# A change to a kernel

A Trainium2 kernel in Tile. Each change is traced through the code before it is run; then its result is given, and at the end why.

## The inputs

From the reference program:

~~~python
D_MODEL = 1024
BATCH = 1
SEQ = 1024
DEPTH = 1
DEC_BATCH = 1
DEC_SEQ = 64
PAST_LEN = 128
CHUNK = 64
SB_HEADS = 8
SB_HEAD_DIM = 128
SB_WIDTH = SB_HEADS * SB_HEAD_DIM
SB_BLOCK = 128
LRU_WIDTH = 1024
LRU_BLOCKS = 8
LRU_BLOCK_DIM = LRU_WIDTH // LRU_BLOCKS
CONV_WIDTH = 4
LRU_C = 8.0
MEM_TOKENS = 256
MEM_HEADS = 4
MEM_HEAD_DIM = 256
MEM_WIDTH = MEM_HEADS * MEM_HEAD_DIM
N_BRANCH = 3
FFN_HIDDEN = -(-8 * D_MODEL // (3 * 256)) * 256
IN_WIDTH = 3 * SB_WIDTH + 2 * LRU_WIDTH + MEM_WIDTH + N_BRANCH * D_MODEL
EPS = 1e-6
kernel_name = "stickbreak_rglru_memxattn_encoder_step"
~~~

The reference program's inputs, by name, type and shape:

~~~text
x_prompt: float32 [1, 1024, 1024]
x_sample: float32 [1, 64, 1024]
mem_prompt: float32 [1, 256, 1024]
cache_sb_k: float32 [1, 1, 8, 128, 128]
cache_sb_v: float32 [1, 1, 8, 128, 128]
state_conv: float32 [1, 1, 3, 1024]
state_lru_h: float32 [1, 1, 1024]
cache_mem_k: float32 [1, 1, 4, 256, 256]
cache_mem_v: float32 [1, 1, 4, 256, 256]
norm_mix_g: float32 [1, 1024]
w_in: float32 [1, 1024, 9216]
b_merge: float32 [1, 3072]
conv_w: float32 [1, 4, 1024]
conv_b: float32 [1, 1024]
lru_wa: float32 [1, 8, 128, 128]
lru_ba: float32 [1, 1024]
lru_wx: float32 [1, 8, 128, 128]
lru_bx: float32 [1, 1024]
lru_a_logit: float32 [1, 1024]
q_norm_g: float32 [1, 256]
k_norm_g: float32 [1, 256]
mem_norm_g: float32 [1, 1024]
w_mem_k: float32 [1, 1024, 1024]
w_mem_v: float32 [1, 1024, 1024]
w_br_sb: float32 [1, 1024, 1024]
w_br_lru: float32 [1, 1024, 1024]
w_br_mem: float32 [1, 1024, 1024]
w_out: float32 [1, 1024, 1024]
norm_ffn_g: float32 [1, 1024]
w_ffn_gate: float32 [1, 1024, 2816]
w_ffn_up: float32 [1, 1024, 2816]
w_ffn_down: float32 [1, 2816, 1024]
~~~

## The kernel

This version passes the check below. Parts that the changes do not touch are left out, as marked.

~~~python
import math
from contextlib import ExitStack
import concourse.bass as bass
import concourse.tile as tile
from concourse import mybir
from concourse._compat import with_exitstack
from concourse.masks import make_identity
F32 = mybir.dt.float32
F32R = mybir.dt.float32r
BF16 = mybir.dt.bfloat16
AF = mybir.ActivationFunctionType
ALU = mybir.AluOpType
PSUM = bass.MemoryType.PSUM
DRAM = bass.MemoryType.DRAM
P = 128
D = 1024
KT = D // P
SEQ = 1024
DSEQ = 64
T = SEQ + DSEQ
NTOK = 9
CH = ((0, 364), (364, 364), (728, 360))
PAST = 128
H = 8
MEM = 256
MH = 4
MHD = 256
# ... lines 28 to 31 left out
CQ, CK, CV, CXL, CGL, CQM, CGATE = 0, 1024, 2048, 3072, 4096, 5120, 6144
LT = 1092
LCH = ((0, 364), (364, 364), (728, 364))
LSEG = ((0, SEQ), (SEQ + 3, DSEQ))
@with_exitstack
def kernel_body(ctx: ExitStack, tc: tile.TileContext, x_prompt, x_sample, mem_prompt, cache_sb_k, cache_sb_v,
                      state_conv, state_lru_h, cache_mem_k, cache_mem_v, norm_mix_g, w_in, b_merge, conv_w, conv_b,
                      lru_wa, lru_ba, lru_wx, lru_bx, lru_a_logit, q_norm_g, k_norm_g, mem_norm_g, w_mem_k, w_mem_v,
                      w_br_sb, w_br_lru, w_br_mem, w_out, norm_ffn_g, w_ffn_gate, w_ffn_up, w_ffn_down,
                      y_prompt, y_sample, o_sbk_p, o_sbv_p, o_conv_p, o_h_p, o_mk, o_mv,
                      o_sbk_s, o_sbv_s, o_conv_s, o_h_s):
    nc = tc.nc
    V, S, G, TE = nc.vector, nc.scalar, nc.gpsimd, nc.tensor
    cst = ctx.enter_context(tc.tile_pool(name="cst", bufs=1))
# ... lines 46 to 51 stand in the diff
        (h_eng or S.copy)(h, src)
        (l_eng or V).tensor_sub(l, src, f32(h))
    def load_raw(src, name):
        k, n = src.shape[0] // P, src.shape[1]
        raw = wpl.tile([P, T], F32, tag="raw", name=name, bufs=RAWB)
        v = raw[:, : k * n].rearrange("p (k n) -> p k n", k=k)
# ... lines 58 to 63 stand in the diff
        wl = wpl.tile([P, KT, P], F32R, tag="wl", name=name + "l")
        split(wh[:, :nk], wl[:, :nk], v, l_eng=l_eng)
        return wh, wl
    def mm3(out, lh, ll, rh, rl, start, stop):
# ... lines 68 to 78 stand in the diff
    def rstd(pool, ss, width, name):
        r = pool.tile(list(ss.shape), F32, tag=name, name=name)
        V.tensor_scalar(r, ss, 1.0 / width, EPS, op0=ALU.mult, op1=ALU.add)
        G.tensor_tensor(r, r, mhalf[: ss.shape[0], : ss.shape[1]], op=ALU.pow)
        return r
    ident = cst.tile([P, P], F32, name="ident")
    make_identity(nc, ident)
    identb = cst.tile([P, P], BF16, name="identb")
    V.tensor_copy(identb, ident)
    mask = cst.tile([P, P], BF16, name="mask")
    G.memset(mask, 0.0)
    G.affine_select(mask, mask, pattern=[[-1, P]], compare_op=ALU.is_gt, fill=MASKED, base=0, channel_multiplier=1)
    ones1 = cst.tile([P, 1], F32, name="ones1")
    V.memset(ones1, 1.0)
    mhalf = cst.tile([P, 16], F32, name="mhalf")
# ... lines 94 to 99 stand in the diff
    PNM, PNF, PNE = 128, 136, 144
    clog = cst.tile([P, 8], F32, name="clog")
    nclog = cst.tile([P, 8], F32, name="nclog")
    with ExitStack() as c1:
        sb = c1.enter_context(tc.tile_pool(name="sb", bufs=2))
# ... lines 105 to 112 stand in the diff
        ptags = ("e", "e", "e", "kvf", "kvf")
        xts = []
        for t in range(NTOK):
            n = P if t < 8 else DSEQ
            xt = sb.tile([P, T], F32, tag=ptags[t % 5], name=f"x{t}", bufs=3 if ptags[t % 5] == "e" else 2)
            nc.sync.dma_start(xt[:n, :D], x_prompt[0, t * P:(t + 1) * P, :] if t < 8 else x_sample[0])
            xts.append((xt, n))
        pt = ps.tile([P, 2, 512], F32, tag="z", name="prt", bufs=2)
        TE.transpose(pt[:, 0, :24], pr2[:24, :], ident[:24, :24])
        V.tensor_copy(prm[:, PNM:], pt[:, 0, :24])
        for g in range(3):
            for t in range(3 * g, 3 * g + 3):
                xt, n = xts[t]
                junk = ps.tile([P, 2, 512], F32, tag="z", name="junk", bufs=2)
                S.activation(junk[:n].rearrange("p a b -> p (a b)"), xt[:n, :D], AF.Square,
                             accum_out=ssx[:n, t:t + 1])
                r = rstd(sb, ssx[:n, t:t + 1], D, "rx")
                V.tensor_scalar(xt[:n, :D], xt[:n, :D], r, None, op0=ALU.mult)
# ... lines 131 to 137 stand in the diff
                gk = prm[:, PNM + k:PNM + k + 1]
                S.activation(Ah[k][:, c0:c0 + w], p[:, :w], AF.Copy, scale=gk)
                V.scalar_tensor_tensor(Al[k][:, c0:c0 + w], p[:, :w], gk, f32(Ah[k][:, c0:c0 + w]),
                                       op0=ALU.mult, op1=ALU.subtract)
        for off, src in ((PB, b_merge[0]), (PCB, conv_b[0]), (PBA, lru_ba[0]), (PBX, lru_bx[0]),
                         (PAL, lru_a_logit[0]), (PSH, state_lru_h[0, 0]), (PQG, q_norm_g[0])):
            v = rows(src)
            nc.scalar.dma_start(pr1[off:off + v.shape[0], :], v)
        nc.scalar.dma_start(pr1[PCW:PCW + 32, :], conv_w[0].rearrange("w (r c) -> (w r) c", c=P))
        nc.scalar.dma_start(pr1[PSC:PSC + 24, :], state_conv[0, 0].rearrange("w (r c) -> (w r) c", c=P))
        pt = ps.tile([P, 512], F32, tag="tr", name="prt1")
        TE.transpose(pt[:, :122], pr1[:122, :], ident[:122, :122])
        V.tensor_copy(prm[:, :122], pt[:, :122])
        aTs_h = sb.tile([P, 2, 256], F32R, name="aTs_h", bufs=1)
        aTs_l = sb.tile([P, 2, 256], F32R, name="aTs_l", bufs=1)
        V.memset(f32(aTs_h), 0.0)
        V.memset(f32(aTs_l), 0.0)
        S.preload_act_table_set("natural_log_exp_and_others")
        X = (Ah, Al)
        inv = 1.0 / math.sqrt(P)
        def sb_proj(h):
            qh = sb.tile([P, T], F32R, tag="qh", name=f"qh{h}")
            ql = sb.tile([P, T], F32R, tag="ql", name=f"ql{h}")
            kh = sb.tile([P, 1280], F32R, tag="kh", name=f"kh{h}")
# ... lines 162 to 175 stand in the diff
                    n = P if g < 2 else DSEQ
                    p = ps.tile([P, 512], F32, tag="tr", name="kvt")
# ... lines 178 to 184 stand in the diff
                                          st.rearrange("p (t d) -> p t d", d=P))
                    else:
                        nc.sync.dma_start(out_s, st[:n, :P])
                    if dst is not None:
                        t0 = 4 * g if g < 2 else 9
                        dh = dst[0][:n, t0:t0 + m, :].rearrange("p t d -> p (t d)")
                        dl = dst[1][:n, t0:t0 + m, :].rearrange("p t d -> p (t d)")
                        split(dh, dl, st[:n, :m * P], l_eng=G)
            kf = sb.tile([P, T], F32, tag="kvf", name=f"kf{h}")
            def k_ev(ci, s, n, p):
                V.tensor_copy(kf[:, s:s + n], p)
                m = min(n, SEQ - s)
                split(kh[:, s:s + m], kl[:, s:s + m], kf[:, s:s + m], l_eng=G)
# ... lines 198 to 204 stand in the diff
            G.memset(f32(kh[:, 1216:]), 0.0)
            G.memset(f32(kl[:, 1216:]), 0.0)
            split(vh[:, 8, :], vl[:, 8, :], past[:, P:2 * P], l_eng=G)
# ... lines 208 to 214 stand in the diff
            ev = e if len(z.shape) == 2 else e.rearrange("p (a b) -> p a b", a=z.shape[1])
            S.activation(ev, z, AF.Abs)
            S.activation(e, e, AF.Exp, scale=-1.0)
            S.activation(e, e, AF.Ln, bias=1.0)
            V.scalar_tensor_tensor(ev, z, 0.0, ev, op0=ALU.max, op1=ALU.add)
            V.tensor_tensor_scan(e[:, ::-1], ones1[:n].to_broadcast([n, L]), e[:, ::-1], 0.0,
                                 op0=ALU.mult, op1=ALU.add)
            V.tensor_sub(ev, z, ev)
            S.activation(e, e, AF.Exp)
        def sb_attn(h, qkv):
            qh, ql, kh, kl, vh, vl = qkv
            def o_out(p, s, n):
                ot = sb.tile([P, 256], F32, tag="ot", name="ot")
                S.copy(ot[:, :n], p[:, :n])
                nc.sync.dma_start(o_scr[0][h][:, s:s + n], ot[:, :n])
            for pr in range(4):
                es = []
                for i in (2 * pr, 2 * pr + 1):
# ... lines 233 to 237 left out
                    for a in range(nh):
                        last = a == nh - 1
                        mm3(z[:, a, :wd], qh[:, d0:d0 + P], ql[:, d0:d0 + P], kh[:, a * wd:(a + 1) * wd],
                            kl[:, a * wd:(a + 1) * wd], True, not last)
                        if last:
# ... lines 243 to 246 left out
                av = ps.tile([P, 512], F32, tag="av", name="av")
                nkb = 2 * pr + 2
                for g0 in range(0, nkb, 4):
# ... lines 250 to 252 left out
                    for half in range(2):
                        n = min(gn, nkb - 1 + half - g0)
                        p = ps.tile([P, 4, P], F32, tag="tr", name="at")
                        for j in range(n):
                            kb = g0 + j
                            TE.transpose(p[:, j, :], es[half][:, kb * P:(kb + 1) * P], ident)
                        cs = slice(half * P, half * P + P)
                        split(ah[:, :n, cs], al[:, :n, cs], p[:, :n, :])
                        if n < gn:
                            G.memset(f32(ah[:, n, cs]), 0.0)
                            G.memset(f32(al[:, n, cs]), 0.0)
                    for j in range(gn):
                        kb = g0 + j
                        mm3(av[:, :256], vh[:, kb, :], vl[:, kb, :], ah[:, j, :], al[:, j, :], kb == 0, kb == nkb - 1)
                o_out(av, pr * 256, 256)
            z = ps.tile([P, 2, 512], F32, tag="z", name="zs", bufs=2)
            zs = z[:DSEQ, 0, :256]
            mm3(zs, qh[:, SEQ:T], ql[:, SEQ:T], kh[:, SEQ:], kl[:, SEQ:], True, False)
            TE.matmul(z[:DSEQ, 0, P:256], identb[:DSEQ, :DSEQ], mask[:DSEQ, :], start=False, stop=True)
            e = sb.tile([P, T], F32, tag="e", name="es", bufs=3)
            break_weights(e[:DSEQ, :256], zs, DSEQ, 256)
            p = ps.tile([P, 512], F32, tag="tr", name="ats")
            TE.transpose(p[:, :DSEQ], e[:DSEQ, :P], ident[:DSEQ, :DSEQ])
            TE.transpose(p[:DSEQ, P:P + DSEQ], e[:DSEQ, P:P + DSEQ], ident[:DSEQ, :DSEQ])
            split(aTs_h[:, 0, :DSEQ], aTs_l[:, 0, :DSEQ], p[:, :DSEQ])
            split(aTs_h[:DSEQ, 1, :DSEQ], aTs_l[:DSEQ, 1, :DSEQ], p[:DSEQ, P:P + DSEQ])
            av = ps.tile([P, 512], F32, tag="av", name="avs")
            mm3(av[:, :256], vh[:, 8, :], vl[:, 8, :], aTs_h[:, 0, :], aTs_l[:, 0, :], True, False)
            mm3(av[:, :256], vh[:DSEQ, 9, :], vl[:DSEQ, 9, :], aTs_h[:DSEQ, 1, :], aTs_l[:DSEQ, 1, :], False, True)
            o_out(av, SEQ, DSEQ)
        cur = sb_proj(0)
        for h in range(H):
            nxt = None
# ... lines 286 to 291 stand in the diff
        ps = c2.enter_context(tc.tile_pool(name="ps2", bufs=1, space=PSUM))
        al = prm[:, PAL:PAL + 8]
        t1 = lp.tile([P, 8], F32, name="sp1", bufs=1)
        t2 = lp.tile([P, 8], F32, name="sp2", bufs=1)
        t3 = lp.tile([P, 8], F32, name="sp3", bufs=1)
        S.activation(t1, al, AF.Abs)
        S.activation(t1, t1, AF.Exp, scale=-1.0)
        V.tensor_scalar(t2, t1, 2.0, None, op0=ALU.add)
# ... lines 300 to 303 left out
        for m in (15, 13, 11, 9, 7, 5, 3, 1):
            V.tensor_mul(t3, t3, t2)
            V.tensor_scalar(t3, t3, 1.0 / m, None, op0=ALU.add)
        V.scalar_tensor_tensor(t1, t1, 2.0, t3, op0=ALU.mult, op1=ALU.mult)
        V.tensor_scalar(t2, al, -1.0, 0.0, op0=ALU.mult, op1=ALU.max)
        V.tensor_add(t1, t1, t2)
        V.tensor_scalar(clog, t1, LRU_C, None, op0=ALU.mult)
        V.tensor_scalar(nclog, t1, -LRU_C, None, op0=ALU.mult)
        gwh, gwl = [], []
        for nm, src in (("wa", lru_wa), ("wx", lru_wx)):
            raw = wpl.tile([P, T], F32, tag="raw", name=nm + "r", bufs=RAWB)
            rv = raw[:, :D].rearrange("p (k n) -> p k n", k=KT)
            nc.sync.dma_start(rv, src[0].rearrange("b p e -> p b e"))
            a = lp.tile([P, KT, P], F32R, name=nm + "h", bufs=1)
            b = lp.tile([P, KT, P], F32R, name=nm + "l", bufs=1)
            split(a, b, rv)
            gwh.append(a)
            gwl.append(b)
        tail = lp.tile([P, 8, KT], F32, name="tail", bufs=1)
        for n in range(KT):
            col = lambda o: prm[:, o + n:o + n + 1]
            xl = lp.tile([P, LT + 3], F32, tag="xl", name=f"xl{n}")
            G.memset(xl[:, 0:3], 0.0)
            G.memset(xl[:, LT + 2:], 0.0)
            G.tensor_copy(xl[:, SEQ + 3:SEQ + 6], prm[:, PSC + n:PSC + 24:8])
            def x_ev(ci, s, m, p):
                a = min(m, SEQ - s)
                V.tensor_copy(xl[:, 3 + s:3 + s + a], p[:, :a])
# ... lines 332 to 338 stand in the diff
            G.memset(gl[:, SEQ:SEQ + 3], 0.0)
            G.memset(gl[:, LT - 1:], 0.0)
            def g_ev(ci, s, m, p):
                a = min(m, SEQ - s)
                S.activation(gl[:, s:s + a], p[:, :a], AF.Gelu_apprx_tanh)
# ... lines 344 to 350 stand in the diff
                V.scalar_tensor_tensor(xc, xl[:, i:i + LT], prm[:, PCW + 8 * i + n:PCW + 8 * i + n + 1], xc,
                                       op0=ALU.mult, op1=ALU.add)
            xh = lp.tile([P, LT], F32R, tag="xh", name=f"xh{n}", bufs=1)
            xr = lp.tile([P, LT], F32R, tag="xr", name=f"xr{n}", bufs=1)
            split(xh, xr, xc)
            rg = lp.tile([P, LT], F32, tag="rg", name=f"rg{n}", bufs=1)
            ig = lp.tile([P, LT], F32, tag="ig", name=f"ig{n}")
            for gi, (dst, bo) in enumerate(((rg, PBA), (ig, PBX))):
                for s, m in LCH:
                    p = ps.tile([P, 512], F32, tag="gt", name="gt", bufs=3)
                    mm3(p[:, :m], gwh[gi][:, n, :], gwl[gi][:, n, :], xh[:, s:s + m], xr[:, s:s + m], True, True)
                    S.activation(dst[:, s:s + m], p[:, :m], AF.Sigmoid, bias=col(bo))
# ... lines 363 to 365 left out
            S.activation(th, rg, AF.Tanh, scale=clog[:, n:n + 1])
            S.activation(aa, rg, AF.Exp, scale=nclog[:, n:n + 1])
            G.tensor_mul(a2, aa, aa)
            G.tensor_mul(ig, ig, xc)
            V.scalar_tensor_tensor(th, a2, 1.0, th, op0=ALU.add, op1=ALU.mult)
            S.activation(th, th, AF.Sqrt)
            V.tensor_mul(th, th, ig)
            hh = lp.tile([P, LT], F32, tag="a2", name=f"hh{n}", bufs=1)
            for gi, (s, m) in enumerate(LSEG):
                init = 0.0 if gi == 0 else col(PSH)
                V.tensor_tensor_scan(hh[:, s:s + m], aa[:, s:s + m], th[:, s:s + m], init, op0=ALU.mult, op1=ALU.add)
                G.tensor_copy(tail[:, 6 + gi, n:n + 1], hh[:, s + m - 1:s + m])
# ... lines 378 to 383 stand in the diff
        V.tensor_copy(to, p[:64, :P])
        for dst, a, b in ((o_conv_p[0, 0].rearrange("w (r c) -> (w r) c", c=P), 0, 24),
                          (o_conv_s[0, 0].rearrange("w (r c) -> (w r) c", c=P), 24, 48),
                          (o_h_p[0, 0].rearrange("(r c) -> r c", c=P), 48, 56),
# ... lines 388 to 395 stand in the diff
            for a in range(2):
# ... lines 397 to 403 stand in the diff
        nc.sync.dma_start(gkr, k_norm_g)
        G.partition_broadcast(gkb, gkr)
        mTh = mk.tile([P, KT, MEM], F32R, name="mTh", bufs=1)
        mTl = mk.tile([P, KT, MEM], F32R, name="mTl", bufs=1)
        mts = []
        for t in range(2):
            mt = mk.tile([P, D], F32, tag="mt", name=f"mt{t}")
            nc.sync.dma_start(mt, mem_prompt[0, t * P:(t + 1) * P, :])
            jk = mk.tile([P, D], F32, tag="jk", name=f"jk{t}", bufs=1)
            ss = mk.tile([P, 1], F32, tag="ss", name="ssm", bufs=4)
            S.activation(jk, mt, AF.Square, accum_out=ss)
            r = rstd(mk, ss, D, "rm")
            V.tensor_scalar(mt, mt, r, None, op0=ALU.mult)
            mts.append(mt)
        for k in range(KT):
            p = ps.tile([P, 512], F32, tag="tr", name="mtp", bufs=2)
            for t in range(2):
                TE.transpose(p[:, t * P:(t + 1) * P], mts[t][:, k * P:(k + 1) * P], ident)
            gk = prm[:, PNE + k:PNE + k + 1]
# ... lines 423 to 429 stand in the diff
            return p[:n, :MHD]
        def sq_sum(pool, p, n):
            jk = pool.tile([P, MHD], F32, tag="jk2", name="jk2", bufs=1)
            ss = pool.tile([P, 1], F32, tag="ss", name="ssk", bufs=4)
            S.activation(jk[:n], p, AF.Square, accum_out=ss[:n])
            return rstd(pool, ss[:n], MHD, "rk")
        mTh_k = [mTh[:, k, :] for k in range(KT)]
        mTl_k = [mTl[:, k, :] for k in range(KT)]
        for m in range(MH):
            w = load_w2(w_mem_k[0, :, m * MHD:(m + 1) * MHD], f"wmk{m}")
            for t in range(2):
                p = tok_proj(w, mTh_k, mTl_k, t * P, P)
                r = sq_sum(mk, p, P)
                ko = mk.tile([P, MHD], F32, tag="ko", name="ko", bufs=3)
                V.scalar_tensor_tensor(ko, p, r, gkb, op0=ALU.mult, op1=ALU.mult)
                nc.sync.dma_start(o_mk[0, 0, m, t * P:(t + 1) * P, :], ko)
            w = load_w2(w_mem_v[0, :, m * MHD:(m + 1) * MHD], f"wmv{m}")
            for t in range(2):
                p = tok_proj(w, mTh_k, mTl_k, t * P, P)
# ... lines 449 to 454 stand in the diff
        pTs_l = mp.tile([P, 2, 256], F32R, name="pTs_l", bufs=1)
        V.memset(f32(pTs_h), 0.0)
        V.memset(f32(pTs_l), 0.0)
        isq = 1.0 / math.sqrt(MHD)
        def mem_kv(src_k, src_v, nm):
            raw = wpl.tile([P, T], F32, tag="raw", name=nm + "raw", bufs=RAWB)
            raw = raw[:, :D].rearrange("p (t d) -> p t d", d=MHD)
            nc.sync.dma_start(raw[:, 0:2, :], src_k.rearrange("(t p) d -> p t d", p=P))
            nc.sync.dma_start(raw[:, 2:4, :], src_v.rearrange("(t p) d -> p t d", p=P))
            kh = mp.tile([P, 2, MEM], F32R, tag="kth" + nm[0], name=nm + "kh")
            kl = mp.tile([P, 2, MEM], F32R, tag="ktl" + nm[0], name=nm + "kl")
            vh = mp.tile([P, 2, MHD], F32R, tag="vth" + nm[0], name=nm + "vh")
            vl = mp.tile([P, 2, MHD], F32R, tag="vtl" + nm[0], name=nm + "vl")
            p = ps.tile([P, 2, MEM], F32, tag="tr", name="ktp", bufs=2)
            for c in range(2):
                for t in range(2):
                    TE.transpose(p[:, c, t * P:(t + 1) * P], raw[:, t, c * P:(c + 1) * P], ident)
            for c in range(2):
                gq = prm[:, PQG + c:PQG + c + 1]
                S.activation(kh[:, c, :], p[:, c, :], AF.Copy, scale=gq)
# ... lines 475 to 484 stand in the diff
                kh, kl, vh, vl = kvp if g < 2 else kvs
                if g < 2:
                    pTh = mp.tile([P, 2, 512], F32R, tag="pth", name="pth")
                    pTl = mp.tile([P, 2, 512], F32R, tag="ptl", name="ptl")
                else:
# ... lines 490 to 515 stand in the diff
                    for c in range(2):
                        TE.transpose(pt[:, c * P:c * P + n], pe[:n, c * P:(c + 1) * P], ident[:n, :n])
                    pv = pt[:, :2 * P].rearrange("p (c t) -> p c t", c=2)[:, :, :n]
# ... lines 519 to 525 stand in the diff
                    ot = mp.tile([P, 512], F32, tag="omt", name="omt")
# ... lines 527 to 588 stand in the diff
                if g < 2:
                    for j in range(4):
                        TE.transpose(p[:, j * P:(j + 1) * P], rv[:, 4 * g + j, :], ident)
                else:
                    TE.transpose(p[:, :DSEQ], rs, ident[:DSEQ, :DSEQ])
                n = 512 if g < 2 else DSEQ
                S.copy(mg[f][:, g * 512:g * 512 + n], p[:, :n])
            gk = prm[:, PNF + f:PNF + f + 1]
            def ev(ci, s, n, p):
                d = mg[f][:, s:s + n]
                V.tensor_add(d, d, p)
                S.activation(Bh[f][:, s:s + n], d, AF.Copy, scale=gk)
                V.scalar_tensor_tensor(Bl[f][:, s:s + n], d, gk, f32(Bh[f][:, s:s + n]),
                                       op0=ALU.mult, op1=ALU.subtract)
# ... lines 603 to 612 stand in the diff
            TE.matmul(stp[:n, t:t + 1], ssq[:, t * P:t * P + n], ones1, start=True, stop=True)
        st = cst.tile([P, NTOK], F32, name="st")
        V.memset(st, 1.0)
# ... lines 616 to 623 stand in the diff
            for j in range(4 if g < 2 else 1):
                t = 4 * g + j
                n = P if g < 2 else DSEQ
                TE.transpose(p[:, j * P:j * P + n], rt[:n, t:t + 1].to_broadcast([n, P]), ident[:n, :n])
# ... lines 628 to 642 stand in the diff
            hh = act.tile([P, T], F32R, tag=f"Ah{j % 6}", name=f"hh{j}")
# ... lines 644 to 655 stand in the diff
            for j in js:
                ffn_up(j, sil)
                if j + 1 < NH:
                    sil = ffn_gate(j + 1)
            fin = gi == len(groups) - 1
            Xg = ([hid_h[j] for j in js], [hid_l[j] for j in js])
            for f in range(KT):
# ... lines 663 to 669 stand in the diff
                        n = P if g < 2 else DSEQ
                        p = ps.tile([P, 512], F32, tag="tr", name="ytp", bufs=2)
# ... lines 672 to 678 stand in the diff
                            nc.sync.dma_start(y_prompt[0, g * 512:(g + 1) * 512, fs].rearrange("(t p) n -> p t n", p=P),
                                              yt[:, :512].rearrange("p (t n) -> p t n", n=P))
                        else:
                            nc.sync.dma_start(y_sample[0, :, fs], yt[:n, :P])
_INS = ["x_prompt", "x_sample", "mem_prompt", "cache_sb_k", "cache_sb_v", "state_conv", "state_lru_h", "cache_mem_k",
        "cache_mem_v", "norm_mix_g", "w_in", "b_merge", "conv_w", "conv_b", "lru_wa", "lru_ba", "lru_wx", "lru_bx",
        "lru_a_logit", "q_norm_g", "k_norm_g", "mem_norm_g", "w_mem_k", "w_mem_v", "w_br_sb", "w_br_lru", "w_br_mem",
        "w_out", "norm_ffn_g", "w_ffn_gate", "w_ffn_up", "w_ffn_down"]
_OUTS = [((1, SEQ, D), "float32"), ((1, DSEQ, D), "float32"),
         ((1, 1, H, SEQ, P), "float32"), ((1, 1, H, SEQ, P), "float32"),
         ((1, 1, 3, D), "float32"), ((1, 1, D), "float32"),
         ((1, 1, MH, MEM, MHD), "float32"), ((1, 1, MH, MEM, MHD), "float32"),
         ((1, 1, H, DSEQ, P), "float32"), ((1, 1, H, DSEQ, P), "float32"),
         ((1, 1, 3, D), "float32"), ((1, 1, D), "float32")]
def kernel(**inputs):
# ... lines 694 to 698 left out
    for name in _INS:
        a = np.ascontiguousarray(inputs[name])
        arrays[f"in_{name}_dram"] = a
        args.append(nc.dram_tensor(f"in_{name}_dram", a.shape, mybir.dt.from_np(a.dtype), kind="ExternalInput").ap())
    for i, (shape, dtype) in enumerate(_OUTS):
        args.append(nc.dram_tensor(f"out_{i}_dram", shape, mybir.dt.from_np(np.dtype(dtype)),
# ... lines 705 to 709 left out
~~~

## The check

Each version is built for the chip and then run in the instruction-level simulator with its race detector on. The run must end, and the outputs must be finite and agree with the reference within bounds. A version can fail by a data race, a semaphore race, a deadlock, NaN or inf, wrong values, a read of memory that it has not written, or a refusal by the build. The simulator fills memory that was never written with NaN and refuses most reads of bytes that still belong to an earlier tile. Tile gives a tile its slot at its first write; tiles of one tag take their slots in the order in which the code first writes them, while other ready work may be reordered; a deadlock over slots is found when the kernel is built. The race detector takes semaphore waits and drains, with what follows from them, as order. Queue order serves between TensorE's matmuls and transposes, except in the row-tile case below; on another engine it does not order a compute instruction's write after an earlier compute instruction's read, whatever the distance. It also counts as data races, when nothing orders them, two engines on one PSUM bank and 32-partition quadrant, reads included; two matmuls from different row tiles of one tiling mode into one bank and quadrant; and two Pool instructions in which different Q7 cores both read or both write the same 16 partitions, the cores being counted from each operand's start partition. A wait on an engine's compute instruction covers its earlier compute instructions. Most reads of SBUF or PSUM bytes last written under another tensor's name are refused, padding included.

## Change 1, to the kernel above

~~~diff
--- before.py
+++ after.py
@@ -46,6 +46,7 @@
     act = ctx.enter_context(tc.tile_pool(name="act", bufs=1))
     wpl = ctx.enter_context(tc.tile_pool(name="wpl", bufs=2))
     drm = ctx.enter_context(tc.tile_pool(name="drm", bufs=1, space=DRAM))
+    psm = ctx.enter_context(tc.tile_pool(name="psm", bufs=2, space=PSUM))
     def f32(t):
         return t.bitcast(F32)
     def split(h, l, src, h_eng=None, l_eng=None):
@@ -58,6 +59,10 @@
         nc.sync.dma_start(v, src.rearrange("(k p) n -> p k n", p=P))
         return v
     RAWB = 3
+    GATES_SB = (1, 1, 1, 1, 1, 1, 1, 2)
+    GATES_LRU = (0, 1, 0, 1, 0, 1, 0, 2)
+    GATES_MK = 3
+    GATES_MEM = (1, 1, 2, 3)
     def load_w(src, name, nk=KT, l_eng=None):
         v = load_raw(src, name + "r")
         wh = wpl.tile([P, KT, P], F32R, tag="wh", name=name + "h")
@@ -68,11 +73,11 @@
         TE.matmul(out, lh, rh, start=start, stop=False)
         TE.matmul(out, lh, rl, start=False, stop=False)
         TE.matmul(out, ll, rh, start=False, stop=stop)
-    def proj(ps, w, X, evac, nk=KT, chunks=CH, bufs=None):
+    def proj(w, X, evac, nk=KT, ps=None, bufs=2):
         wh, wl = w
         Xh, Xl = X
-        for ci, (s, n) in enumerate(chunks):
-            p = ps.tile([P, 512], F32, tag="mm", name="mm", bufs=bufs)
+        for ci, (s, n) in enumerate(CH):
+            p = (ps or psm).tile([P, 512], F32, tag="mm", name="mm", bufs=bufs)
             for k in range(nk):
                 mm3(p[:, :n], wh[:, k, :], wl[:, k, :], Xh[k][:, s:s + n], Xl[k][:, s:s + n], k == 0, k == nk - 1)
             evac(ci, s, n, p[:, :n])
@@ -94,6 +99,17 @@
     V.memset(mhalf, -0.5)
     Ah = [act.tile([P, T], F32R, name=f"Ah{k}", tag=f"Ah{k}") for k in range(KT)]
     Al = [act.tile([P, T], F32R, name=f"Al{k}", tag=f"Al{k}") for k in range(KT)]
+    gates_left = [(b, f) for b in range(3) for f in range(KT)]
+    def gate_tiles(count, eng=None):
+        for _ in range(min(count, len(gates_left))):
+            b, f = gates_left.pop(0)
+            def ev(ci, s, n, p):
+                st = wpl.tile([P, 512], F32, tag="stg", name="gst", bufs=3)
+                V.tensor_scalar(st[:, :n], p, prm[:, PB + 8 * b + f:PB + 8 * b + f + 1], None, op0=ALU.add)
+                nc.sync.dma_start(g_scr[b][f][:, s:s + n], st[:, :n])
+            c0 = CGATE + b * D + f * P
+            proj(load_w(w_in[0, :, c0:c0 + P], f"wg{b}{f}", l_eng=eng), (Ah, Al), ev)
+    g_scr = [[drm.tile([P, T], F32, name=f"g{b}_{k}") for k in range(KT)] for b in range(3)]
     o_scr = [[drm.tile([P, T], F32, name=f"o{b}_{k}") for k in range(KT)] for b in range(3)]
     prm = cst.tile([P, 152], F32, name="prm")
     PB, PCW, PCB, PBA, PBX, PAL, PSC, PSH, PQG = 0, 24, 56, 64, 72, 80, 88, 112, 120
@@ -105,8 +121,8 @@
         ps = c1.enter_context(tc.tile_pool(name="ps1", bufs=1, space=PSUM))
         def rows(src):
             return src.rearrange("(r c) -> r c", c=P)
-        pr1 = sb.tile([P, P], F32, tag="stg", name="pr1", bufs=3)
-        pr2 = sb.tile([P, P], F32, tag="stg", name="pr2", bufs=3)
+        pr1 = sb.tile([P, P], F32, name="pr1", bufs=1)
+        pr2 = sb.tile([P, P], F32, name="pr2", bufs=1)
         for off, src in ((PNM, norm_mix_g[0]), (PNF, norm_ffn_g[0]), (PNE, mem_norm_g[0])):
             nc.scalar.dma_start(pr2[off - P:off - P + 8, :], rows(src))
         ssx = sb.tile([P, NTOK], F32, name="ssx", bufs=1)
@@ -131,7 +147,7 @@
             c0 = g * 384
             w = min(384, T - c0)
             for k in range(KT):
-                p = ps.tile([P, 512], F32, tag="mm", name="xp", bufs=2)
+                p = psm.tile([P, 512], F32, tag="mm", name="xp")
                 for j in range(3):
                     xt, n = xts[3 * g + j]
                     TE.transpose(p[:, j * P:j * P + n], xt[:n, k * P:(k + 1) * P], ident[:n, :n])
@@ -162,14 +178,14 @@
             kl = sb.tile([P, 1280], F32R, tag="kl", name=f"kl{h}")
             vh = sb.tile([P, 10, P], F32R, tag="vh", name=f"vh{h}")
             vl = sb.tile([P, 10, P], F32R, tag="vl", name=f"vl{h}")
-            past = sb.tile([P, 512], F32, tag="stg", name=f"past{h}", bufs=3)
+            past = wpl.tile([P, 512], F32, tag="stg", name=f"past{h}", bufs=3)
             nc.sync.dma_start(past[:, :P], cache_sb_k[0, 0, h])
             nc.sync.dma_start(past[:, P:2 * P], cache_sb_v[0, 0, h])
             def q_ev(ci, s, n, p):
                 S.activation(qh[:, s:s + n], p, AF.Copy, scale=inv)
                 V.scalar_tensor_tensor(ql[:, s:s + n], p, inv, f32(qh[:, s:s + n]), op0=ALU.mult, op1=ALU.subtract)
             w = load_w(w_in[0, :, CQ + h * P:CQ + (h + 1) * P], f"wq{h}", l_eng=G)
-            proj(ps, w, X, q_ev, bufs=2)
+            proj(w, X, q_ev)
             def kv_tokens(src, out_p, out_s, dst=None):
                 for g in range(3):
                     m = 4 if g < 2 else 1
@@ -178,7 +194,7 @@
                     for j in range(m):
                         t = 4 * g + j
                         TE.transpose(p[:n, j * P:(j + 1) * P], src[:, t * P:t * P + n], ident)
-                    st = sb.tile([P, 512], F32, tag="stg", name="kvs", bufs=3)
+                    st = wpl.tile([P, 512], F32, tag="stg", name="kvs", bufs=3)
                     V.tensor_copy(st[:n, :m * P], p[:n, :m * P])
                     if g < 2:
                         nc.sync.dma_start(out_p[g * 512:(g + 1) * 512, :].rearrange("(t p) d -> p t d", p=P),
@@ -198,7 +214,7 @@
                 if m < n:
                     split(kh[:, 1152:1216], kl[:, 1152:1216], kf[:, SEQ:T], l_eng=G)
             w = load_w(w_in[0, :, CK + h * P:CK + (h + 1) * P], f"wk{h}", l_eng=G)
-            proj(ps, w, X, k_ev, bufs=2)
+            proj(w, X, k_ev)
             p = ps.tile([P, 512], F32, tag="tr", name="pkt")
             TE.transpose(p[:, :P], past[:, :P], ident)
             split(kh[:, SEQ:SEQ + PAST], kl[:, SEQ:SEQ + PAST], p[:, :P])
@@ -208,7 +224,7 @@
             kv_tokens(kf, o_sbk_p[0, 0, h], o_sbk_s[0, 0, h])
             vf = sb.tile([P, T], F32, tag="kvf", name=f"vf{h}")
             w = load_w(w_in[0, :, CV + h * P:CV + (h + 1) * P], f"wv{h}", l_eng=G)
-            proj(ps, w, X, lambda ci, s, n, p: V.tensor_copy(vf[:, s:s + n], p), bufs=2)
+            proj(w, X, lambda ci, s, n, p: V.tensor_copy(vf[:, s:s + n], p))
             kv_tokens(vf, o_sbv_p[0, 0, h], o_sbv_s[0, 0, h], dst=(vh, vl))
             return qh, ql, kh, kl, vh, vl
         def break_weights(e, z, n, L):
@@ -286,6 +302,7 @@
             sb_attn(h, cur)
             if h + 1 < H:
                 nxt = sb_proj(h + 1)
+            gate_tiles(GATES_SB[h], G)
             cur = nxt
     with ExitStack() as c2:
         lp = c2.enter_context(tc.tile_pool(name="lp", bufs=2))
@@ -332,7 +349,7 @@
                 if a < m:
                     V.tensor_copy(xl[:, SEQ + 6:SEQ + 6 + DSEQ], p[:, a:m])
             w = load_w(w_in[0, :, CXL + n * P:CXL + (n + 1) * P], f"wxl{n}")
-            proj(ps, w, (Ah, Al), x_ev, bufs=4)
+            proj(w, (Ah, Al), x_ev, ps=ps, bufs=3)
             G.tensor_copy(tail[:, 0:3, n], xl[:, SEQ:SEQ + 3])
             G.tensor_copy(tail[:, 3:6, n], xl[:, SEQ + 3 + DSEQ:SEQ + 6 + DSEQ])
             gl = lp.tile([P, LT], F32, tag="gl", name=f"gl{n}")
@@ -344,7 +361,7 @@
                 if a < m:
                     S.activation(gl[:, SEQ + 3:SEQ + 3 + DSEQ], p[:, a:m], AF.Gelu_apprx_tanh)
             w = load_w(w_in[0, :, CGL + n * P:CGL + (n + 1) * P], f"wgl{n}")
-            proj(ps, w, (Ah, Al), g_ev, bufs=4)
+            proj(w, (Ah, Al), g_ev, ps=ps, bufs=3)
             xc = lp.tile([P, LT], F32, tag="xc", name=f"xc{n}")
             V.tensor_scalar(xc, xl[:, :LT], prm[:, PCW + n:PCW + n + 1], col(PCB), op0=ALU.mult, op1=ALU.add)
             for i in range(1, 4):
@@ -378,6 +395,7 @@
                 V.tensor_mul(gl[:, s:s + m], gl[:, s:s + m], hh[:, s:s + m])
             nc.sync.dma_start(o_scr[1][n][:, :SEQ], gl[:, :SEQ])
             nc.sync.dma_start(o_scr[1][n][:, SEQ:], gl[:, SEQ + 3:SEQ + 3 + DSEQ])
+            gate_tiles(GATES_LRU[n])
         p = ps.tile([P, 512], F32, tag="gt", name="tt", bufs=3)
         TE.transpose(p[:64, :P], tail.rearrange("p a b -> p (a b)"), ident)
         to = lp.tile([64, P], F32, name="to", bufs=1)
@@ -388,8 +406,9 @@
                           (o_h_s[0, 0].rearrange("(r c) -> r c", c=P), 56, 64)):
             nc.sync.dma_start(dst, to[a:b, :])
     with ExitStack() as c3:
-        wp2 = c3.enter_context(tc.tile_pool(name="wp2", bufs=2))
         ps = c3.enter_context(tc.tile_pool(name="ps3", bufs=1, space=PSUM))
+        c3a = ExitStack()
+        wp2 = c3a.enter_context(tc.tile_pool(name="wp2", bufs=2))
         def load_w2(src, name):
             wh = wp2.tile([P, KT, MHD], F32R, tag="w2h", name=name + "h")
             wl = wp2.tile([P, KT, MHD], F32R, tag="w2l", name=name + "l")
@@ -397,7 +416,6 @@
                 raw = load_raw(src[a * 512:(a + 1) * 512, :], f"{name}r{a}")
                 split(wh[:, 4 * a:4 * a + 4, :], wl[:, 4 * a:4 * a + 4, :], raw)
             return wh, wl
-        c3a = ExitStack()
         mk = c3a.enter_context(tc.tile_pool(name="mk", bufs=2))
         gkb = mk.tile([P, MHD], F32, name="gkb", bufs=1)
         gkr = mk.tile([1, MHD], F32, name="gkr", bufs=1)
@@ -423,7 +441,7 @@
             S.activation(mTh[:, k, :], p[:, :MEM], AF.Copy, scale=gk)
             V.scalar_tensor_tensor(mTl[:, k, :], p[:, :MEM], gk, f32(mTh[:, k, :]), op0=ALU.mult, op1=ALU.subtract)
         def tok_proj(w, lh, ll, c0, n):
-            p = ps.tile([P, 512], F32, tag="mm", name="mm3", bufs=3)
+            p = psm.tile([P, 512], F32, tag="mm", name="mm3")
             for k in range(KT):
                 cs = slice(c0, c0 + n)
                 mm3(p[:n, :MHD], lh[k][:, cs], ll[k][:, cs], w[0][:, k, :], w[1][:, k, :], k == 0, k == KT - 1)
@@ -449,6 +467,7 @@
                 vo = mk.tile([P, MHD], F32, tag="ko", name="vo", bufs=3)
                 V.tensor_copy(vo, p)
                 nc.sync.dma_start(o_mv[0, 0, m, t * P:(t + 1) * P, :], vo)
+        gate_tiles(GATES_MK)
         c3a.close()
         mp = c3.enter_context(tc.tile_pool(name="mp", bufs=2))
         pTs_h = mp.tile([P, 2, 256], F32R, name="pTs_h", bufs=1)
@@ -475,10 +494,39 @@
                 V.scalar_tensor_tensor(kl[:, c, :], p[:, c, :], gq, f32(kh[:, c, :]), op0=ALU.mult, op1=ALU.subtract)
             split(vh, vl, raw[:, 2:4, :], l_eng=G)
             return kh, kl, vh, vl
-        for m in range(MH):
+        def q_proj(m):
+            qh, ql = [], []
+            sq = mp.tile([P, T], F32, tag="sq", name=f"sq{m}", bufs=1)
+            for c in range(2):
+                h = mp.tile([P, T], F32R, tag=f"qh{c}", name=f"qh{m}{c}")
+                l = mp.tile([P, T], F32R, tag=f"ql{c}", name=f"ql{m}{c}")
+                qh.append(h)
+                ql.append(l)
+                def ev(ci, s, n, p):
+                    split(h[:, s:s + n], l[:, s:s + n], p)
+                    if c == 0:
+                        S.activation(sq[:, s:s + n], p, AF.Square)
+                    else:
+                        t = mp.tile([P, 364], F32, tag="sqt", name="sqt")
+                        S.activation(t[:, :n], p, AF.Square)
+                        G.tensor_add(sq[:, s:s + n], sq[:, s:s + n], t[:, :n])
+                c0 = CQM + m * MHD + c * P
+                proj(load_w(w_in[0, :, c0:c0 + P], f"wqm{m}{c}"), (Ah, Al), ev)
+            p = ps.tile([P, 512], F32, tag="av", name="ssq", bufs=2)
+            for t in range(NTOK):
+                n = P if t < 8 else DSEQ
+                TE.matmul(p[:n, t:t + 1], sq[:, t * P:t * P + n], ones1, start=True, stop=True)
+            ss = mp.tile([P, NTOK], F32, tag="ssq", name="ssq_s")
+            V.memset(ss, 1.0)
+            V.tensor_copy(ss[:, :8], p[:, :8])
+            V.tensor_copy(ss[:DSEQ, 8:9], p[:DSEQ, 8:9])
+            ri = rstd(mp, ss, MHD, "ri")
+            V.tensor_scalar(ri, ri, isq, None, op0=ALU.mult)
             kvp = mem_kv(o_mk[0, 0, m], o_mv[0, 0, m], f"p{m}")
             kvs = mem_kv(cache_mem_k[0, 0, m], cache_mem_v[0, 0, m], f"s{m}")
-            w = load_w2(w_in[0, :, CQM + m * MHD:CQM + (m + 1) * MHD], f"wqm{m}")
+            return qh, ql, ri, kvp, kvs
+        def mem_attn(m, qk):
+            qh, ql, ri, kvp, kvs = qk
             for g in range(3):
                 nt = 4 if g < 2 else 1
                 n = P if g < 2 else DSEQ
@@ -490,26 +538,17 @@
                     pTh, pTl = pTs_h, pTs_l
                 for j in range(nt):
                     t = 4 * g + j
-                    p = tok_proj(w, Ah, Al, t * P, n)
-                    r = sq_sum(mp, p, n)
-                    qn = mp.tile([P, MHD], F32, tag="qn", name="qn", bufs=3)
-                    V.tensor_scalar(qn[:n], p, r, None, op0=ALU.mult)
-                    pt = ps.tile([P, 512], F32, tag="tr", name="qtp", bufs=2)
+                    sc = ps.tile([P, 512], F32, tag="sc", name="sc", bufs=2)
+                    ts = slice(t * P, t * P + n)
                     for c in range(2):
-                        TE.transpose(pt[:, c * P:c * P + n], qn[:n, c * P:(c + 1) * P], ident[:n, :n])
-                    qth = mp.tile([P, 2, P], F32R, tag="qth", name="qth", bufs=3)
-                    qtl = mp.tile([P, 2, P], F32R, tag="qtl", name="qtl", bufs=3)
-                    pv = pt[:, :2 * P].rearrange("p (c t) -> p c t", c=2)[:, :, :n]
-                    split(qth[:, :, :n], qtl[:, :, :n], pv)
-                    sc = ps.tile([P, 512], F32, tag="sc", name="sc", bufs=2)
-                    for c in range(2):
-                        mm3(sc[:n, :MEM], qth[:, c, :n], qtl[:, c, :n], kh[:, c, :], kl[:, c, :], c == 0, c == 1)
+                        mm3(sc[:n, :MEM], qh[c][:, ts], ql[c][:, ts], kh[:, c, :], kl[:, c, :], c == 0, c == 1)
                     mx = mp.tile([P, 1], F32, tag="mx", name="mx", bufs=4)
                     V.reduce_max(mx[:n], sc[:n, :MEM], axis=mybir.AxisListType.X)
-                    V.tensor_scalar(mx[:n], mx[:n], -isq, None, op0=ALU.mult)
-                    pe = mp.tile([P, MEM], F32, tag="pe", name="pe", bufs=3)
+                    rt = ri[:n, t:t + 1]
+                    V.tensor_scalar(mx[:n], mx[:n], rt, -1.0, op0=ALU.mult, op1=ALU.mult)
+                    pe = mp.tile([P, MEM], F32, tag="pe", name="pe", bufs=4)
                     sm = mp.tile([P, 1], F32, tag="sm", name="sm", bufs=4)
-                    S.activation(pe[:n], sc[:n, :MEM], AF.Exp, bias=mx[:n], scale=isq, accum_out=sm[:n])
+                    S.activation(pe[:n], sc[:n, :MEM], AF.Exp, bias=mx[:n], scale=rt, accum_out=sm[:n])
                     V.reciprocal(sm[:n], sm[:n])
                     V.tensor_scalar(pe[:n], pe[:n], sm[:n], None, op0=ALU.mult)
                     pt = ps.tile([P, 512], F32, tag="tr", name="ptp", bufs=2)
@@ -519,7 +558,7 @@
                     split(pTh[:, :, j * P:j * P + n], pTl[:, :, j * P:j * P + n], pv)
                 wd = 512 if g < 2 else 256
                 for c in range(2):
-                    av = ps.tile([P, 512], F32, tag="av", name="avm")
+                    av = ps.tile([P, 512], F32, tag="av", name="avm", bufs=2)
                     for kb in range(2):
                         cs = slice(c * P, (c + 1) * P)
                         mm3(av[:, :wd], vh[:, kb, cs], vl[:, kb, cs], pTh[:, kb, :wd], pTl[:, kb, :wd], kb == 0, kb == 1)
@@ -527,62 +566,60 @@
                     nw = 512 if g < 2 else DSEQ
                     S.copy(ot[:, :nw], av[:, :nw])
                     nc.sync.dma_start(o_scr[2][2 * m + c][:, g * 512:g * 512 + nw], ot[:, :nw])
+        cur = q_proj(0)
+        for m in range(MH):
+            mem_attn(m, cur)
+            if m + 1 < MH:
+                cur = q_proj(m + 1)
+            gate_tiles(GATES_MEM[m])
     with ExitStack() as c4:
         bp = c4.enter_context(tc.tile_pool(name="bp", bufs=1))
-        c4a = ExitStack()
-        sg = c4a.enter_context(tc.tile_pool(name="sg", bufs=5))
         ps = c4.enter_context(tc.tile_pool(name="ps4", bufs=1, space=PSUM))
-        MMB = 6
+        def proj4(w, X, evac, nk=KT):
+            proj(w, X, evac, nk=nk, ps=ps, bufs=4)
         Bh = [bp.tile([P, T], F32R, name=f"Bh{k}") for k in range(KT)]
         Bl = [bp.tile([P, T], F32R, name=f"Bl{k}") for k in range(KT)]
         mg = [bp.tile([P, T], F32, name=f"mg{k}") for k in range(KT)]
-        def load_B(b):
+        def act_tiles(nm):
+            return [[act.tile([P, T], F32R, tag=f"A{x}{k}", name=f"{nm}{x}{k}") for k in range(KT)] for x in "hl"]
+        def load_branch(b, X):
             for k in range(KT):
                 raw = wpl.tile([P, T], F32, tag="raw", name=f"ob{b}{k}", bufs=RAWB)
                 nc.sync.dma_start(raw, o_scr[b][k])
-                split(Bh[k], Bl[k], raw)
-        gates = {}
-        def gate(b, f):
-            sigs = []
+                split(X[0][k], X[1][k], raw)
+        def branch(b, f, wsrc, X, done=None):
             def ev(ci, s, n, p):
-                st = sg.tile([P, 364], F32, tag="sig", name="sig")
-                S.activation(st[:, :n], p, AF.Sigmoid, bias=prm[:, PB + 8 * b + f:PB + 8 * b + f + 1])
-                sigs.append(st)
-            c0 = CGATE + b * D + f * P
-            proj(ps, load_w(w_in[0, :, c0:c0 + P], f"wg{b}{f}"), (Ah, Al), ev, bufs=MMB)
-            gates[b, f] = sigs
-        def branch(b, f, wsrc, last):
-            sigs = gates.pop((b, f))
-            def ev(ci, s, n, p):
-                st = sigs[ci]
+                st = wpl.tile([P, 512], F32, tag="stg", name="sig", bufs=3)
+                nc.sync.dma_start(st[:, :n], g_scr[b][f][:, s:s + n])
+                S.activation(st[:, :n], st[:, :n], AF.Sigmoid)
                 dst = mg[f][:, s:s + n]
                 if b == 0:
                     V.tensor_mul(dst, st[:, :n], p)
-                    return
-                V.tensor_mul(st[:, :n], st[:, :n], p)
-                G.tensor_add(dst, dst, st[:, :n])
-            proj(ps, load_w(wsrc[0, :, f * P:(f + 1) * P], f"wb{b}{f}"), (Bh, Bl), ev, bufs=MMB)
-        order = [(b, f) for b in range(3) for f in range(KT)]
-        gate(*order[0])
-        load_B(0)
-        for i, (b, f) in enumerate(order):
-            if i + 1 < len(order):
-                gate(*order[i + 1])
-            branch(b, f, (w_br_sb, w_br_lru, w_br_mem)[b], b == 2)
-            if f == KT - 1 and b < 2:
-                load_B(b + 1)
+                else:
+                    V.tensor_mul(st[:, :n], st[:, :n], p)
+                    G.tensor_add(dst, dst, st[:, :n])
+                if done:
+                    split(done[0][f][:, s:s + n], done[1][f][:, s:s + n], dst)
+            proj4(load_w(wsrc[0, :, f * P:(f + 1) * P], f"wb{b}{f}"), X, ev)
+        XB = (Bh, Bl)
+        load_branch(0, XB)
+        X1 = act_tiles("x1")
+        load_branch(1, X1)
         for f in range(KT):
-            for s, n in CH:
-                split(Ah[f][:, s:s + n], Al[f][:, s:s + n], mg[f][:, s:s + n])
-        c4a.close()
-        c4b = ExitStack()
-        sg = c4b.enter_context(tc.tile_pool(name="sgb", bufs=1))
-        ssq = sg.tile([P, T], F32, name="ssq", bufs=1)
+            branch(0, f, w_br_sb, XB)
+        XB2 = XB
+        load_branch(2, XB2)
+        for f in range(KT):
+            branch(1, f, w_br_lru, X1)
+        XM = act_tiles("xm")
+        for f in range(KT):
+            branch(2, f, w_br_mem, XB2, done=XM)
+        ssq = wpl.tile([P, T], F32, tag="raw", name="ssq", bufs=RAWB)
         for f in range(KT):
             raw = wpl.tile([P, T], F32, tag="raw", name=f"xr{f}", bufs=RAWB)
             rv = raw[:, :D].rearrange("p (t n) -> p t n", n=P)
             nc.sync.dma_start(rv, x_prompt[0, :, f * P:(f + 1) * P].rearrange("(t p) n -> p t n", p=P))
-            rs = sg.tile([DSEQ, P], F32, tag="xrs", name=f"xrs{f}")
+            rs = wpl.tile([P, 512], F32, tag="stg", name=f"xrs{f}", bufs=3)[:DSEQ, :P]
             nc.sync.dma_start(rs, x_sample[0, :, f * P:(f + 1) * P])
             for g in range(3):
                 p = ps.tile([P, 512], F32, tag="tr", name="xtp", bufs=2)
@@ -603,10 +640,10 @@
                 if f == 0:
                     G.tensor_mul(ssq[:, s:s + n], d, d)
                 else:
-                    sq = sg.tile([P, 364], F32, tag="sq", name="sq")
+                    sq = wpl.tile([P, 512], F32, tag="stg", name="sq", bufs=3)
                     G.tensor_mul(sq[:, :n], d, d)
                     G.tensor_add(ssq[:, s:s + n], ssq[:, s:s + n], sq[:, :n])
-            proj(ps, load_w(w_out[0, :, f * P:(f + 1) * P], f"wo{f}"), (Ah, Al), ev, bufs=MMB)
+            proj4(load_w(w_out[0, :, f * P:(f + 1) * P], f"wo{f}"), XM, ev)
         stp = ps.tile([P, 512], F32, tag="tr", name="stp", bufs=2)
         for t in range(NTOK):
             n = P if t < 8 else DSEQ
@@ -616,8 +653,6 @@
         V.tensor_copy(st[:, :8], stp[:, :8])
         V.tensor_copy(st[:DSEQ, 8:9], stp[:DSEQ, 8:9])
         rt = rstd(cst, st, D, "rt")
-        c4b.close()
-        sg = c4.enter_context(tc.tile_pool(name="sgc", bufs=4))
         R = act.tile([P, T], F32, tag="Ah7", name="R")
         for g in range(3):
             p = ps.tile([P, 512], F32, tag="tr", name="rbp", bufs=2)
@@ -628,15 +663,14 @@
             n = 512 if g < 2 else DSEQ
             V.tensor_copy(R[:, g * 512:g * 512 + n], p[:, :n])
         def ffn_gate(j):
-            sil = []
+            sil = act.tile([P, T], F32, tag=("Ah6", "Al6")[j % 2], name=f"sil{j}")
             def ev(ci, s, n, p):
-                t = sg.tile([P, 364], F32, tag="sig", name="sil")
-                V.tensor_mul(t[:, :n], p, R[:, s:s + n])
-                S.activation(t[:, :n], t[:, :n], AF.Silu)
-                sil.append(t)
-            proj(ps, load_w(w_ffn_gate[0, :, j * P:(j + 1) * P], f"fg{j}"), (Bh, Bl), ev, bufs=MMB)
+                t = sil[:, s:s + n]
+                V.tensor_mul(t, p, R[:, s:s + n])
+                S.activation(t, t, AF.Silu)
+            proj4(load_w(w_ffn_gate[0, :, j * P:(j + 1) * P], f"fg{j}"), (Bh, Bl), ev)
             return sil
-        us = [act.tile([P, T], F32, tag=tg, name="us" + tg) for tg in ("Ah6", "Al6", "Al7")]
+        ut = act.tile([P, T], F32, tag="Al7", name="ut")
         NH = FFN // P
         hid_h, hid_l = {}, {}
         def ffn_up(j, sil):
@@ -644,12 +678,12 @@
             hl = act.tile([P, T], F32R, tag=f"Al{j % 6}", name=f"hl{j}")
             hid_h[j], hid_l[j] = hh, hl
             def ev(ci, s, n, p):
-                t = sil[ci][:, :n]
-                u = us[ci][:, :n]
+                t = sil[:, s:s + n]
+                u = ut[:, s:s + n]
                 V.tensor_mul(u, p, R[:, s:s + n])
                 G.tensor_mul(u, u, t)
                 split(hh[:, s:s + n], hl[:, s:s + n], u)
-            proj(ps, load_w(w_ffn_up[0, :, j * P:(j + 1) * P], f"fu{j}"), (Bh, Bl), ev, bufs=MMB)
+            proj4(load_w(w_ffn_up[0, :, j * P:(j + 1) * P], f"fu{j}"), (Bh, Bl), ev)
         groups = [list(range(0, 6)), list(range(6, 12)), list(range(12, 18)), list(range(18, 22))]
         sil = ffn_gate(0)
         for gi, js in enumerate(groups):
@@ -663,7 +697,7 @@
                 def ev(ci, s, n, p):
                     V.tensor_add(mg[f][:, s:s + n], mg[f][:, s:s + n], p)
                 w = load_w(w_ffn_down[0, js[0] * P:(js[-1] + 1) * P, f * P:(f + 1) * P], f"fd{gi}{f}", nk=len(js))
-                proj(ps, w, Xg, ev, nk=len(js), bufs=MMB)
+                proj4(w, Xg, ev, nk=len(js))
                 if fin:
                     for g in range(3):
                         m = 4 if g < 2 else 1
@@ -672,7 +706,7 @@
                         for q in range(m):
                             t = 4 * g + q
                             TE.transpose(p[:n, q * P:(q + 1) * P], mg[f][:, t * P:t * P + n], ident)
-                        yt = wpl.tile([P, T], F32, tag="raw", name="yt", bufs=RAWB)
+                        yt = act.tile([P, T], F32, tag=("Ah6", "Al6", "Al7")[g], name="yt")
                         S.copy(yt[:n, :m * P], p[:n, :m * P])
                         fs = slice(f * P, (f + 1) * P)
                         if g < 2:
~~~

### Trace

1. The hunks, in order.
- New PSUM pool `psm` (2 bufs); gate constants; `proj` takes `ps=None, bufs=2` and falls back to `psm`.
- `gate_tiles` writes 24 DRAM tiles `g_scr` through wpl tag `stg`.
- `pr1`/`pr2` get own slots; `xp`, `past` and `kvs` move to `psm`/`wpl`; gate calls enter c1 and c2.
- c2 uses 3 `mm` banks; `wp2` moves into `c3a`; `tok_proj` uses `psm`.
- Memory attention: `q_proj`/`mem_attn` replace token-major q; softmax scale becomes `ri`; `av` gets 2 bufs.
- c4: `sig` comes from DRAM, X1/XM use the A tags, and `ssq` takes a `raw` slot.
- FFN: `sil`, `ut` and `yt` sit in Ah6, Al6, Al7.

2. PSUM banks. c1: `psm` 2 + `z` 2×2 + `tr` 1 + `av` 1 = 8. c2: 2 + `mm` 3 + `gt` 3 = 8. c3: 2 + `tr` 2 + `sc` 2 + `av` 2 = 8. c4: 2 + `mm` 4 + `tr` 2 = 8. Each meets the 8 banks exactly.

3. SBUF common part, small tiles rounded to 32 bytes: act 16×4352 = 69632; wpl raw 13056, wh+wl 16384, stg 6144; cst about 1920. Sum 107136. The Trainium skill's SBUF page gives about 208 KiB after descriptor scratch, so about 105,700 remain.

4. c4: `bp` holds 24 × 4352 = 104448, total 211584, which fits with about 1,200 bytes over. The old version had 100992 + 104448 + 5×1472 = 212800, consistent with that limit.

5. c3 `mp`: pTs 4096; eight k/v tags 32768; pth/ptl 16384; sq 4352; four q tags ×2 34816; sqt 2944; ssq and ri 256; mx and sm 256; pe 4096; omt 4096. Sum 104064, total 211200, fits. `wp2` (32768) is gone by then because it belongs to `c3a`, closed before `mp` opens. `load_w2`, `tok_proj` and `sq_sum` are called only before that close.

6. c1: `sb` loses 6144 of stg and gains 1024. e 13056, kvf 8704, q 17408, k 20480, v 20480, ot 2048, aTs 4096, pr 1024, small 128 give 87424. The tiles `ah`/`al` are in left-out lines; at [P,4,256] with two bufs they add 16384, giving 103808 and a total of 210944. Their bufs are not printed. c2 grows by 6144 on a pool of about 70 KB by its printed tiles, well below the limit.

7. Do all gates get written? GATES_SB sums to 9, GATES_LRU to 5, MK 3, MEM 7: 24 = 3×8. First trip: (0,0) after head 0; middle: the tenth, (1,1), after LRU n=1; last: (2,7) after m=3. Columns `CGATE + b*D + f*P` and bias `PB + 8*b + f` match the old gate. `prm` is filled from `pr1` before any call. Every chunk read by `branch` uses the same `CH` bounds as the writes, so `g_scr` is fully written under its own name. Reads come after Ah/Al are last used by gates, and the late-bound `b,f` are used inside the same trip.

8. Does `stg` with 3 slots lock? In `sb_proj`, `past` takes one; its last reader is the `vh[:, 8, :]` split, ahead of the first `kvs`. Each `kvs` leaves after its DMA and split. `gst` is local to a chunk. No holder waits on a later stg tile. In c4, `sig` is consumed in its own chunk, and `xrs` is released by its transpose before the `sq` tiles appear. Closed.

9. Does `ssq` in `raw` lock? Its first write is `G.tensor_mul(ssq...)` in the evacuation of f=0, after xr0 and the wo0 raw were first written. It stays live until the `stp` matmuls after f=7. xr1, wo1, ..., wo7 then need slots; the other two become free as each split or transpose ends. Slots come from a free pool, so only two rotate and no tile needs the `ssq` slot. If slots were handed out in strict rotation, xr2 would want it and a cycle would appear; the free-pool rule closes that.

10. Do the A tags collide? X1 is first written after all gate, LRU, and q projections, the last readers of Ah/Al. XM[f] is first written in `branch(2, f)`, after all eight `branch(1, f)` read X1. `load_branch(2, XB2)` rewrites the same Bh/Bl tiles after branch 0's reads; those dependencies are tracked. mg[f] is copied to XM by `split` before the x transpose overwrites mg[f].

11. R takes Ah7 after w_out's reads of XM. FFN: sil0 Ah6, sil1 Al6, sil2 Ah6 once `ffn_up(0)` has read sil0. sil6 is made before group 0's down projection, and hidden tiles use only indices 0 to 5. Last: sil20 Ah6, sil21 Al6, `ut` Al7, all read before the first `yt`. `yt` for g=2 writes `[:64, :128]` and the DMA reads just that.

12. q algebra. Old: score from q·r, Exp scale isq. New: score from q, `ri = rstd*isq`, bias = -max·ri, scale = ri. `ri` is positive, so the maximum is the same and the values match up to rounding. The norm gain stays in `kh` through `gq`.

13. Sum of squares: c=0 writes `sq` from ScalarE, c=1 adds through SBUF-only Pool operands. Matmul t writes `p[:n, t:t+1]` with start; t=8 writes 64 rows. The Trainium skill's PSUM page says a first matmul clears bits and not data, so columns 0 to 7 survive. `ss` is preset to 1.0, so rows 64 to 127 of column 8 are defined. `mhalf[:128, :9]` fits its 16 columns.

14. The evacuation reads `p` from ScalarE (copy, Square) and VectorE (subtract). These share one bank; Tile serializes same-bank pairs of engines within a tensor. Pool operands start at partition 0, so core alignment holds. `qh[c][:, ts]` is F32R with 128 or 64 columns, a legal stationary operand. The per-partition `scale=rt` is an allowed ScalarE pointer operand.

15. Order over o_mk: the writes of `c3a` precede `mem_kv` as before, only the place of the call changed. `q_proj(m+1)` follows `mem_attn(m)` and the k/v and q tags have two slots, so no pending reader is blocked.

16. Forecast: no certain fault appears. The riskiest new access is `ssq` kept in the three-slot `raw` tag, closed by free-pool slot assignment with two slots left; next are the narrow SBUF totals, which the byte sums keep below the limit, save for the left-out `ah`/`al` lines. The version should pass.

Verdict before the run: it passes the check (chance of passing: 84 in 100).

### Result

The version passed the check.

## Why change 1 passed

A near version produced NaN or inf:

~~~text
NonfiniteError: g2_7_124 has 46592 nan elements, 100%
~~~

From that version to this one:

~~~diff
--- before.py
+++ after.py
@@ -63,5 +63,5 @@
     GATES_LRU = (0, 1, 0, 1, 0, 1, 0, 2)
     GATES_MK = 3
-    GATES_MEM = (1, 1, 1, 3)
+    GATES_MEM = (1, 1, 2, 3)
     def load_w(src, name, nk=KT, l_eng=None):
         v = load_raw(src, name + "r")
~~~

The new scheme splits each gate's work in two. `gate_tiles` computes it early and stores it in `g_scr[b][f]`, and `branch` later loads it with `nc.sync.dma_start(st[:, :n], g_scr[b][f][:, s:s + n])`. Nothing in `branch` checks that the gate was produced, so the call budgets must sum to the 3 × 8 = 24 entries of `gates_left`.

They do. `GATES_SB` gives 9, `GATES_LRU` 5, `GATES_MK` 3 and `GATES_MEM = (1, 1, 2, 3)` 7.

The near version has `(1, 1, 1, 3)`, which gives 6 and a total of 23. `gates_left.pop(0)` goes in order, so the one gate left over is (2, 7). `branch(2, 7)` then reads DRAM that was never written. The message names `g2_7`, and its 46592 elements are 128 × 364, the first chunk of `CH`, all NaN.

The rule comes from the check's description, that never-written memory holds NaN, and from the message. Too large a sum would be harmless because of `min(count, len(gates_left))`; too small a sum is silent until the load.

On a chip. No chip run of this version is shown, and a pass in the simulator leaves that open.

The trace in hindsight. The forecast was right. Step 7 decided it: it summed the four budgets to "24 = 3×8" and placed the last gate, (2,7), after m=3. This is the entry that the near version leaves out.

The recount confirms the bank totals of 8, the common 107136 bytes, and the totals 211584, 211200 and 210944 from the stated terms.

Step 6 rested on an assumption for `ah`/`al`, whose lines are left out, and on an approximate size for the c2 pool. The pass settles that both fit. It also settles the doubt of step 9: `ssq` held in tag `raw` causes no slot deadlock.

Step 16 named `ssq` as the riskiest access, though the near version shows the gate count was also a fragile place; step 7 had closed it.

To carry over. When a change moves work into a list drained by separate call budgets and read back later from DRAM scratch, sum the budgets against the list's length and name the last entry written before its read.
